# A change to a kernel

A Trainium2 kernel in raw Bass. Each change is traced through the code before it is run; then its result is given, and at the end why.

## The inputs

From the reference program:

~~~python
D_MODEL = 1024
BATCH = 1
SEQ = 256
DEPTH = 2
D_MIX = D_MODEL
SSD_INNER = D_MODEL // 2
SSD_HEAD_DIM = 64
SSD_HEADS = SSD_INNER // SSD_HEAD_DIM
SSD_GROUPS = 2
SSD_HEADS_PER_GROUP = SSD_HEADS // SSD_GROUPS
SSD_STATE = 64
SSD_CONV = 4
SSD_CHUNK = 128
SSD_CONV_DIM = SSD_INNER + 2 * SSD_GROUPS * SSD_STATE
DT_MIN = 0.001
DT_MAX = 0.1
MLA_HEADS = 4
MLA_Q_RANK = D_MODEL // 4
MLA_KV_RANK = D_MODEL // 8
MLA_NOPE = 64
MLA_ROPE = 32
MLA_V = 64
MLA_OUT = MLA_HEADS * MLA_V
MLA_SCALE = (MLA_NOPE + MLA_ROPE) ** -0.5
MLA_Q_BLOCK = 128
ROPE_THETA = 10000.0
GM_GROUPS = 4
GM_GROUP_DIM = 64
GM_WIDTH = GM_GROUPS * GM_GROUP_DIM
GM_CHUNK = 128
IN_SIZES = (SSD_INNER, SSD_INNER, SSD_GROUPS * SSD_STATE, SSD_GROUPS * SSD_STATE, SSD_HEADS,
            MLA_Q_RANK, MLA_KV_RANK, MLA_ROPE, GM_WIDTH, GM_WIDTH)
D_IN = sum(IN_SIZES)
D_FF = 2816
N_EXPERTS = 8
TOP_K = 2
DN_ALPHA = (2 * DEPTH) ** 0.25
DN_BETA = (8 * DEPTH) ** -0.25
LN_EPS = 1e-5
RMS_EPS = 1e-6
def setup_inputs(seed=0):
    out = dict(first_inputs(seed))
    for name, value in second_inputs(seed + 1).items():
        if name != "x":
            out[name + "_2"] = value
    return out
def setup_inputs(seed=0):
    import zlib
    import numpy as np
    out = dict(_drawn_inputs(seed))
    spreads = {}
    factors = {'ssd_conv_b': 3.813,
     'ssd_d': 4.956,
     'ssd_norm_w': 4.964,
     'mla_q_norm': 8.0,
     'mla_kv_norm': 8.0,
     'gm_ln_g': 8.0,
     'gm_ln_b': 8.0,
     'b_mod_2': 3.017,
     'norm_mix_2': 8.0,
     'moba_q_norm_2': 8.0,
     'moba_k_norm_2': 8.0,
     'moba_out_norm_2': 8.0,
     'diff_q_norm_2': 8.0,
     'diff_k_norm_2': 8.0,
     'diff_lambda_2': 4.617,
     'diff_subln_2': 8.0,
     'norm_ffn_2': 7.094}
    for name, (base, spread) in spreads.items():
        noise = np.random.default_rng([zlib.crc32(name.encode()), seed]).standard_normal(out[name].shape)
        drawn = base * np.exp(spread * noise) if base else spread * noise
        out[name] = __import__('jax').numpy.asarray(drawn.astype(out[name].dtype))
    for name, factor in factors.items():
        out[name] = (out[name] * factor).astype(out[name].dtype)
    return out
~~~

## The kernel

This version passes the check below. Parts that the changes do not touch are left out, as marked.

~~~python
from contextlib import ExitStack, nullcontext
import concourse.bass as bass
from concourse import mybir
F32 = mybir.dt.float32
I32 = mybir.dt.int32
F32R = mybir.dt.float32r
ALU = mybir.AluOpType
ACT = mybir.ActivationFunctionType
AXX = mybir.AxisListType.X
ALPHA = (2 * 2) ** 0.25
LAM_INIT = [0.2, 0.35550906759096926]
MLA_SCALE = 96 ** -0.5
NEG = -1e30
NS = 6
# ... lines 15 to 30 left out
    def wait_ge(self, sem, value):
        return self
    def then_inc(self, sem, by):
        return self
# ... lines 35 to 46 left out
        self.tiles, self.of_key = tiles, {}
        self.start()
    def start(self):
        self.i, self.held = 0, [None] * len(self.tiles)
# ... lines 51 to 53 left out
        before, self.held[b] = self.held[b], key
        self.of_key[key] = self.tiles[b]
        return self.tiles[b], before
    def of(self, *key):
        return self.of_key.get(key, self.tiles[0])
def hybrid_kernel(nc, a, out):
    ctx = ExitStack()
    with ctx:
# ... lines 62 to 76 left out
        hh = sb("hh", [128, 8, 256], F32R)
        XN, xl = sb_over("XN", [128, 2, 1024], "xl")
        YT, yl = sb_over("YT", [128, 8, 256], "yl")
# ... lines 80 to 123 left out
        lam = sb("lam", [128, 2])
        le = sb("le", [128, 4])
        bank = [ctx.enter_context(nc.psum_tensor(f"bank{i}", [128, 512], F32)) for i in range(8)]
        Y = [bank[0:2], bank[2:4]]
        R = Banks(bank[4:8])
        R2 = Banks(bank[1:4])
# ... lines 130 to 194 left out
        def stat(n, *name):
            if name not in columns:
                if column[0] + n > 256:
                    column[0] = 0
                columns[name] = st[:, column[0]:column[0] + n]
                column[0] += n
            return columns[name]
# ... lines 202 to 217 left out
        def block(key, *parts):
            where[key] = len(plan)
            plan.append((key, parts))
# ... lines 221 to 257 left out
        def weave(main, extra, lead=2, tail=1):
# ... lines 259 to 274 left out
        put_blocks(first_win[8:] + rowblocks(("wout", 0), a["w_out"][0]))
        ON_PE = [("mod", 0, 0, 0), ("mod", 0, 1, 0)] + [("mod", 0, 2, p) for p in range(4)]
        WHOLE = [("wout", l, i) for l in range(2) for i in (2, 3)]
        put_blocks(weave(ffn_blocks((("ffn", 0), a["ffn_w1"][0], a["ffn_w3"][0], a["ffn_w2"][0])),
                         mods((1, 2), (4, 0), (4, 1), (2, 0), (2, 1), (2, 2), (3, 0), (3, 1))))
# ... lines 280 to 286 stand in the diff
            put_blocks(weave(ffn_blocks((("ffn2", l), a["w_gate_2"][l], a["w_up_2"][l], a["w_down_2"][l])),
                             mods((5, 2), (6, 0), (6, 1), (6, 2), (7, 0), (7, 1), (7, 2)) if l == 0 else []))
        split = [key for key, _ in plan if key[0] != "mod" and key not in WHOLE]
        turn_of = {key: i for i, key in enumerate(split)}
        moe0, moe1 = turn_of["moe", 0, "w1", 0, 0], turn_of["moe", 7, "w2", 10]
        EARLY = 2
        STAGE = [("win", 0, 1280), ("ffn", 0, "w1", 0, 0), ("win", 1, 1280), ("moe", 0, "w1", 0, 0),
                 ("win2", 0, 6), ("ffn2", 0, "w1", 0, 0), ("win2", 1, 6), ("ffn2", 1, "w1", 0, 0)]
# ... lines 295 to 328 left out
        main, many, few = Signals("main"), Signals("many"), Signals("few")
# ... lines 330 to 338 left out
        def at(*name):
            if counting[0]:
                return main.act.sem, 0
            return when[name]
# ... lines 343 to 361 left out
        def ahead(i, look=2):
            for k in range(i + 2, i + look + 1):
                if k >= len(split) or (split[k][0:2] != split[i][0:2] and split[k][0] in ("win", "ffn", "win2", "ffn2", "moe")):
                    return min(k - 1, len(split) - 1)
            return min(i + look, len(split) - 1, moe0 + EARLY - 1 if i < moe0 else len(split))
        def tensor_program(pe):
            R.start()
            def psum(*key):
                ps, before = R.take(key)
                if before is not None:
                    pe.wait_ge(*at("free", *before))
                return ps
            def psum2(*key):
                ps, before = R2.take(key)
                if before is not None:
                    pe.wait_ge(*at("free", *before))
                return ps
            def weights(s, *key):
                i = turn_of[key]
                pe.wait_ge(*at("lo", home(s, i), i))
                return tile_of(i)
            def product(ps, xh, xl, wh, wl, first, last):
                pe.matmul(ps, xh, wh, start=first, stop=False)
                pe.matmul(ps, xh, wl, start=False, stop=False)
                return pe.matmul(ps, xl, wh, start=False, stop=last)
            def gemv(key):
# ... lines 388 to 396 left out
                x.then_inc(*main.prod(("mod used", m, j, p)))
            def first_gate(p):
# ... lines 399 to 409 left out
                x.then_inc(*main.prod(("mod used", 0, 2, p)))
# ... lines 411 to 428 left out
            def summed(place):
                for m, j in sums.get(place, []):
                    if (m, j) == (0, 2):
                        continue
                    v = sums_at(m, j)[0]
                    if j < 2:
                        ps = psum("sum", m, j)
                        pe.wait_ge(*at("acc", m, j))
                        for i in range(8):
                            x = pe.matmul(ps[:, i:i + 1], v[:, 128 * i:128 * i + 128], ones[:, 0:1], start=True, stop=True)
                        x.then_inc(*main.small(("sum", m, j)))
                    else:
                        pe.wait_ge(*at("acc", m, j))
                        for h in range(2):
                            ps = psum("gatesum", m, h)
                            x = pe.matmul(ps[:, :], ones, v[:, 512 * h:512 * h + 512], start=True, stop=True)
                            x.then_inc(*main.small(("gatesum", m, h), ("sum", m, j)))
            def to_features(key, src, ready, steps=range(4)):
                ban = {}
                for t in range(2):
                    for name in ready[t]:
                        pe.wait_ge(*at(*name))
                    for kk in steps:
                        if t == 0:
                            ban[kk] = psum(*key, kk)
                        for i in range(2):
                            kc = 2 * kk + i
# ... lines 456 to 470 stand in the diff
                    kc, z = 2 * i + k, slice(128 * t, 128 * t + 128)
                    for h in range(2):
                        c = slice(1024 * k + 512 * h, 1024 * k + 512 * h + 512)
                        x = product(Y[t][h][:, :], hh[:, kc, z], yl[:, kc, z], wh[:, c], wl[:, c], first and k == 0, last and k == 1)
                return x
            def last_blocks(name, l, *blocks):
# ... lines 477 to 494 stand in the diff
                    for n in ("w1", "w3"):
                        up(s, key, g, n, m, G == 0 and n == "w1")
                    if G:
                        before, b = groups[G - 1]
                        last = G == len(groups) - 1
                        for i in results_of(b)[:1 if last else 2]:
                            down(s, before, i, range(2), y_free[before])
                last_down(s, key)
            def up(s, key, g, n, m, fresh):
# ... lines 504 to 507 left out
                for k in halves_of(g):
                    wh, wl = weights(s, *key, n, g, k)
                    wh, wl = (w[:, :].rearrange("p (k c) -> p k c", k=steps) for w in (wh, wl))
# ... lines 511 to 517 left out
                    x.then_inc(*s.prod(("use", s.part, (*key, n, g, k)), (s.part, *key, "up", g, n)))
            def down(s, key, i, tiles, y_free):
                if key[0] != "moe" and 0 in tiles:
                    summed(turn_of[(*key, "w2", i)])
                wh, wl = weights(s, *key, "w2", i)
# ... lines 523 to 526 left out
                for t in tiles:
# ... lines 528 to 534 left out
                    if t:
                        x.then_inc(*s.prod((s.part, *key, "down", i, 1), ("use", s.part, (*key, "w2", i))))
                    elif i == 10:
                        x.then_inc(*s.prod((s.part, *key, "down", i, 0)))
            def last_down(s, key):
# ... lines 540 to 542 left out
                for t in range(2):
                    for hf in range(2):
                        for i in (9, 10):
                            wh, wl = weights(s, *key, "w2", i)
# ... lines 547 to 556 left out
                            if names:
                                x.then_inc(*s.prod(*names))
            def attention(A, heads):
# ... lines 560 to 592 left out
            def mixer1(l, m):
# ... lines 594 to 599 left out
                def token_block(c0, n):
                    summed(turn_of["win", l, c0])
                    wh, wl = weights(main, "win", l, c0)
                    wh, wl = (w[:, 0:8 * n].rearrange("p (k c) -> p k c", k=8) for w in (wh, wl))
# ... lines 604 to 609 left out
                    x.then_inc(*main.prod((*M, "token", c0), ("use", "main", ("win", l, c0))))
                def feature_block(c0):
                    summed(turn_of["win", l, c0])
                    wh, wl = weights(main, "win", l, c0)
                    wh, wl = (w[:, 0:2048].rearrange("p (k c) -> p k c", k=8) for w in (wh, wl))
# ... lines 615 to 721 left out
                def whole_block(i, y_free, first):
# ... lines 723 to 733 left out
                    x.then_inc(*main.prod(("use", "main", key)))
# ... lines 735 to 774 left out
                whole_block(2, [(*M, "mla")] + [("free", *key) for key in R2.held if key], True)
                R2.start()
                whole_block(3, [], False)
                to_features((*M, "yT"), YK, [[(*M, "ssd")]] * 2, range(2))
                last_blocks("wout", l, 0, 1)
# ... lines 780 to 798 stand in the diff
                        if kk == 0:
                            pe.wait_ge(*at(*M, "roped", gi))
                        for j in range(4):
# ... lines 802 to 835 stand in the diff
                ps = psum("router")
                pe.wait_ge(*at("router weights"))
                for kc in range(8):
                    if kc % 2 == 0:
                        pe.wait_ge(*at("h", 3, kc // 2))
                    x = product(ps[0:8, 0:256], rth[:, kc, :], rtl[:, kc, :], hh[:, kc, :], hl[:, kc, :], kc == 0, kc == 7)
                x.then_inc(*main.small(("router",)))
                ps = psum("router turned")
# ... lines 844 to 864 left out
            def moe_all():
                y_free = {("moe", e): [("r", 2, t, h) if e == 0 else ("many", e - 1, "kept", t, h) for t in range(2) for h in range(2)] for e in range(8)}
                swiglu(many, [("moe", e) for e in range(8)], 3, y_free)
            def moe_picked():
# ... lines 869 to 896 left out
                def up(G, n):
                    e, g = divmod(G, 6)
                    ps, steps, c = psum("up", G, n), 8 // len(halves_of(g)), 256 * len(results_of(g))
                    for k in halves_of(g):
                        wh, wl = weights(s, "moe", e, n, g, k)
                        for q in range(steps):
# ... lines 903 to 906 left out
                            if kc == 3 and steps == 4:
                                x.then_inc(*s.prod(("use", "few", ("moe", e, n, g, k))))
                            if kc == 3 and n == "w1" and G:
                                turn(G - 1)
                    x.then_inc(*s.prod(("few", "up", G, n), ("use", "few", ("moe", e, n, g, k))))
                def down(G):
# ... lines 913 to 916 left out
                    for i in results_of(g):
                        wh, wl = weights(s, "moe", e, "w2", i)
# ... lines 919 to 924 left out
                        x.then_inc(*s.prod(("few", "down", G), ("use", "few", ("moe", e, "w2", i))))
# ... lines 926 to 1016 left out
        def mla_heads(l):
            M = ("m1", l)
            return [dict(qk=[(qTm[:, h, :], kTm[:, h, :])], v=lambda t, h=h: Vtok[:, t, h, :], out=lambda t, h=h: ov1[:, t, h, :],
                         w=[(*M, nm, hp) for nm in ("qT", "kT") for hp in range(2)] if h == 0 else [], wv=[]) for h in range(4)]
        def qk(gi, h):
            return QK[64 * (h % 2):64 * (h % 2) + 64, gi, h // 2, :]
        def moba_heads(l):
# ... lines 1024 to 1036 stand in the diff
            n = 4 if A[-1] == "mla" else 8
            return stat(2 * n, *A, "sums").rearrange("p (t h) -> p t h", t=2)[:, :, i]
        def scalar_program(act):
            done, roots = [0], {}
            def high_halves(s, upto):
                while done[0] <= upto:
                    i = done[0]
                    n = where[split[i]]
                    act.wait_ge(*at("arrived", n))
                    if i >= NH:
                        j = i - NH
                        if moe0 <= j <= moe1 < i:
                            act.wait_ge(*at("drained", 0))
                        else:
                            act.wait_ge(*at("use", used_in(s, j), split[j]))
                    z = 1344 if split[i][0] == "win" and split[i][2] == 2048 else SLOT
                    act.activation(ring_hi[i % NH][:, 0:z], ring[n % NS][:, 0:z], ACT.Copy).then_inc(*s.hi(("hi", home(s, i), i)))
                    done[0] += 1
            def sd(name, ss):
                act.wait_ge(*at(*name, "var"))
                act.activation(ss, ss, ACT.Sqrt).then_inc(*main.act((*name, "sd")))
            def summed(place):
                for m, j in sums.get(place, []):
                    if j == 2:
                        for h in range(2):
                            act.wait_ge(*at("gatesum", m, h))
                            if h == 0 and m >= NG:
                                act.wait_ge(*at("r", m - NG, 1, 1))
                            ps = R2.of("gatesum", 0, h) if m == 0 else R.of("gatesum", m, h)
                            act.activation(gate[m % NG][:, 512 * h:512 * h + 512], ps[:, :], ACT.Identity, bias=(ones[:, 0:1] if m < 4 else 0.0)).then_inc(
                                *main.act(("gate", m, h), ("free", "gatesum", m, h)))
# ... lines 1068 to 1072 left out
            def together(m):
                if m in TOGETHER:
                    act.wait_ge(*at("sum", m, 1))
                    act.activation(both[:, :], R.of("together", m)[:, 0:16], ACT.Copy).then_inc(*main.act(("sums", m), ("free", "together", m)))
# ... lines 1077 to 1081 left out
            def rms_rows(m, ready):
                roots_next()
                ss = stat(4, "rms", m)
                for t in range(2):
                    for h in range(2):
                        c = slice(512 * h, 512 * h + 512)
                        act.wait_ge(*at(*ready(t, h)))
                        act.activation(XN[:, t, c], X[:, t, c], ACT.Square, accum_out=ss[:, 2 * t + h:2 * t + h + 1]).then_inc(*main.act(("rms", m, t)))
                    sd(("rms", m, t), ss[:, 2 * t:2 * t + 1])
                together(m)
            def modulated(m):
                for odd in (1, 3):
# ... lines 1094 to 1101 left out
                    for kk in (odd - 1, odd):
                        act.wait_ge(*at("hT", m, 2 * kk + 1))
                        act.activation(hh[:, 2 * kk:2 * kk + 2, :], hT[:, 2 * kk:2 * kk + 2, :], ACT.Copy).then_inc(*main.act(("hh", m, kk)))
            def mixed(M, steps, scale):
                for kk in steps:
# ... lines 1107 to 1116 left out
                    act.activation(hh[:, 2 * kk:2 * kk + 2, :], YT[:, 2 * kk:2 * kk + 2, :], ACT.Copy).then_inc(*main.act((*M, "yh", kk)))
            def swiglu(s, *keys):
                groups = [(key, g) for key in keys for g in range(6)]
                for G, (key, g) in enumerate(groups):
# ... lines 1121 to 1136 left out
                    for h in range(len(results_of(g))):
                        act.wait_ge(*at(s.part, *key, "su", g, h))
                        act.activation(fuh[g % 2][:, 2 * h:2 * h + 2, :], fu[g % 2][:, 2 * h:2 * h + 2, :], ACT.Copy).then_inc(*s.act((s.part, *key, "uh", g, h)))
# ... lines 1140 to 1146 left out
            def attention(A, heads, scale):
                n = len(heads)
                for i in range(n + 3):
                    if 0 <= i - 2 < n:
                        act.wait_ge(*at(*A, "turned", i - 2))
                        ps = R.of(*A, "turn", i - 2)
                        act.activation(Ps[:, (i - 2) % 2, :], ps[:, 0:384], ACT.Copy).then_inc(*main.act((*A, "probsT", i - 2), ("free", *A, "turn", i - 2)))
                    if 0 <= i - 3 < n and "lam" in heads[i - 3]:
                        act.wait_ge(*main.act.last())
                        act.wait_ge(*at(*A, "values", i - 3))
                        ps, r, ss = R.of(*A, "values", i - 3), stat(4, *A, "r", i - 3), stat(8, *A, "ss")
# ... lines 1158 to 1172 left out
            def mixer1(l, m):
# ... lines 1174 to 1203 left out
                def latents():
                    act.wait_ge(*main.act.last())
                    for c0, n, s0 in ((8, 256, 88), (264, 128, 90)):
                        for t in range(2):
                            x = act.activation(PT[:, 2896 + 256 * t:2896 + 256 * t + n], P1[:, t, c0:c0 + n], ACT.Square, accum_out=sstat[:, s0 + t:s0 + t + 1])
                            x.then_inc(*main.act((*M, "lat squares")))
# ... lines 1210 to 1223 left out
                def latents_projected():
                    for t in range(2):
                        act.wait_ge(*at(*M, "q", t))
                        ps = R.of(*M, "q", t)
                        act.activation(Qtok[:, t, :, :], ps[:, 0:384].rearrange("p (h c) -> p h c", h=4), ACT.Copy).then_inc(
# ... lines 1229 to 1231 left out
                        act.activation(Ktok[:, t, :, 0:64], kvv[:, :, 0:64], ACT.Copy).then_inc(*main.act())
                        act.activation(Vtok[:, t, :, :], kvv[:, :, 64:128], ACT.Copy).then_inc(*main.act((*M, "kv tokens"), ("free", *M, "kv", t)))
                def heads_turned():
                    for nm, dst in (("qT", qTm), ("kT", kTm)):
                        act.wait_ge(*at(*M, nm, "turned", 1))
                        act.activation(dst[:, 2:4, :], R.of(*M, nm, 1)[0:96, :].rearrange("p (h c) -> p h c", h=2), ACT.Copy).then_inc(
                            *main.act((*M, nm, 1), ("free", *M, nm, 1)))
                def squares():
                    ss = stat(4, *M, "ssd")
                    act.wait_ge(*at(*M, "gated y"))
                    for t in range(2):
                        for g in range(2):
                            c = slice(256 * g, 256 * g + 256)
                            x = act.activation(xdt[:, t, c], xtok[:, t, c], ACT.Square, accum_out=ss[:, 2 * t + g:2 * t + g + 1])
                    x.then_inc(*main.act((*M, "ssd squares")))
# ... lines 1247 to 1262 left out
                def decays():
                    act.wait_ge(*at(*M, "ds"))
                    act.activation(stat(8, *M, "ds"), stat(8, *M, "ds"), ACT.Exp).then_inc(*main.act((*M, "eds")))
                    act.activation(stat(8, *M, "ecs"), stat(24, *M, "cs")[:, 8:16], ACT.Exp).then_inc(*main.act((*M, "ecs")))
                def contents():
                    for g in range(2):
                        act.wait_ge(*at(*M, "cb", g))
                        ps = R2.of(*M, "cb", g)
                        act.activation(cb[:, g, :, :], ps[:, 0:256].rearrange("p (c l) -> p c l", c=2), ACT.Copy).then_inc(*main.act((*M, "cbs", g), ("free", *M, "cb", g)))
# ... lines 1272 to 1275 left out
                def inputs_turned():
                    for t in range(2):
                        act.wait_ge(*at(*M, "xt turned", t))
                        act.activation(xtok[:, t, :], R2.of(*M, "xt", t)[:, :], ACT.Copy).then_inc(*main.act((*M, "xtok", t), ("free", *M, "xt", t)))
                    act.wait_ge(*at(*M, "bt turned"))
                    act.activation(btok[:, :], R2.of(*M, "bt")[:, 0:128], ACT.Copy).then_inc(*main.act((*M, "btok"), ("free", *M, "bt")))
                def states():
                    act.wait_ge(*at(*M, "state"))
                    act.activation(S0[:, :], R2.of(*M, "state")[:, 0:256], ACT.Copy).then_inc(*main.act((*M, "S0"), ("free", *M, "state")))
                def scale(kc):
                    return pA[:, pc + 30 + kc:pc + 31 + kc]
                def out_block(i):
                    high_halves(main, ahead(turn_of["wout", l, i]))
                    summed(turn_of["wout", l, i])
# ... lines 1290 to 1322 left out
                sd((*M, "ssd"), stat(4, *M, "ssd"))
                mixed(M, range(2), scale)
                out_block(0)
                out_block(1)
            def mixer2(l, m):
                M = ("m2", l)
                def project(i, dst, *waits):
                    summed(turn_of["win2", l, i])
                    high_halves(main, ahead(turn_of["win2", l, i]))
# ... lines 1332 to 1338 stand in the diff
                    if gi < 2:
                        act.wait_ge(*at(*M, "roped", gi + 2))
                    s3 = qsq[:, 1024 * (gi % 2):1024 * (gi % 2) + 1024].rearrange("p (t c) -> p t c", t=2)
                    act.activation(s3, GB[:, gi % 2, :, :], ACT.Square).then_inc(*main.act((*M, "squares", gi)))
                def turn_group(gi):
                    act.wait_ge(*at(*M, "group turned", gi, 1))
                    act.activation(QK[:, gi, 2:4, :], R.of(*M, "group", gi, 1)[:, :].rearrange("p (k c) -> p k c", k=2), ACT.Copy).then_inc(
                        *main.act((*M, "group", gi, 1), ("free", *M, "group", gi, 1)))
                def gb(gi, k):
# ... lines 1348 to 1353 stand in the diff
                    act.wait_ge(*at(*M, "moba", "o", 4 * half + 3))
                    act.activation(half_of(XNf[:, 0:1024], half), YK[:, :, 256 * half:256 * half + 256], ACT.Square).then_inc(*main.act((*M, "moba squares", half)))
                def scale(kc):
                    return pB[:, 18 * l + 16:18 * l + 17]
                def out_block(i):
                    summed(turn_of["wout2", l, i])
                    high_halves(main, ahead(turn_of["wout2", l, i]))
                project(6, gb(2, 0))
                project(7, gb(2, 1))
                squares(2)
# ... lines 1364 to 1410 stand in the diff
                sd((*M, "moba", 0), stat(8, *M, "moba ss", 0))
                next(moba)
                half_squares(1)
# ... lines 1414 to 1420 stand in the diff
                act.wait_ge(*at("few", "gathered", 0, 0))
                for k in range(4):
                    x = act.activation(hg[0][:, k, :], R.of("gather", 0, 0)[:, 128 * k:128 * k + 128], ACT.Identity, bias=cols[:, 3, k:k + 1], scale=cols[:, 3, 8 + k:9 + k])
                x.then_inc(*main.act(("free", "gather", 0, 0)))
                act.wait_ge(*main.act.last())
                for half in range(2):
# ... lines 1427 to 1429 left out
                    act.activation(hgh[0][:, z, :], hg[0][:, z, :], ACT.Copy).then_inc(*main.act(("few", "hgh", 0, half)))
            def moe_all():
                swiglu(many, *[("moe", e) for e in range(8)])
            def moe_picked():
# ... lines 1434 to 1444 left out
                def high_rows(e, half):
# ... lines 1446 to 1448 left out
                    act.activation(hgh[e % 3][:, z, :], hg[e % 3][:, z, :], ACT.Copy).then_inc(*s.act(("few", "hgh", e, half)))
                def places_turned(e):
# ... lines 1451 to 1453 left out
                    act.activation(GT[:, e % 2, :], R.of("places turned", e)[:, 0:256], ACT.Copy).then_inc(*s.act(("few", "GT", e), ("free", "places turned", e)))
                def results(e):
# ... lines 1456 to 1458 left out
                    for h in range(2):
                        z = slice(512 * h, 512 * h + 512)
                        act.activation(yh[:, z], Y[e % 2][h][:, :], ACT.Copy).then_inc(*s.act(("few", "yh", e, h)))
                def turn(G):
# ... lines 1463 to 1466 left out
                    act.activation(uhf[:, 512 * (G % 2):512 * (G % 2) + c], R.of("u", G)[:, 0:c], ACT.Copy).then_inc(*s.act(("few", "uh", G)))
                def group(G):
# ... lines 1469 to 1482 left out
                    if G == 0:
                        act.activation(xh, XN[:, :, :], ACT.Copy).then_inc(*s.act(("few", "xh")))
# ... lines 1485 to 1583 left out
        def vector_program(dve):
# ... lines 1585 to 1587 left out
            def settled():
                dve.wait_ge(*vec.last())
# ... lines 1590 to 1613 left out
            def summed(place):
                for m, j in sums.get(place, []):
                    while ("mod", m, j, 3) in mods_left:
                        gemv(mods_left.pop(0))
                    if m == 0 and j < 2:
                        first_columns(j)
                        continue
                    if j == 2:
                        continue
                    dve.wait_ge(*at("sum", m, j))
                    columns_of(m, j, R.of("sum", m, j))
                    main.vec.when["free", "sum", m, j] = main.vec.last()
# ... lines 1626 to 1657 left out
            def rstd(name, ss, n, eps):
                settled()
                dve.tensor_scalar(ss, ss, 1.0 / n, eps, ALU.mult, ALU.add).then_inc(*vec((*name, "var")))
                dve.wait_ge(*at(*name, "sd"))
                dve.reciprocal(ss, ss).then_inc(*vec())
# ... lines 1663 to 1684 left out
            def mean_square(m, t):
                ss = stat(4, "rms", m)
# ... lines 1687 to 1690 left out
            def scaled(m, t):
                ss = stat(4, "rms", m)
# ... lines 1693 to 1798 left out
            def attention(A, heads, scale):
# ... lines 1800 to 1826 left out
                        dve.tensor_tensor(h["dst"], R.of(*A, "values", i - 3)[:, 0:128].rearrange("p (t d) -> p t d", t=2), bc(r.unsqueeze(2), [128, 2, 64]), ALU.mult).then_inc(
                            *vec((*A, "o", i - 3), ("free", *A, "values", i - 3)))
# ... lines 1829 to 1835 left out
                dve.scalar_tensor_tensor(q, r[:, 2:4], head["lam"], ssum[:, 0:2], ALU.mult, ALU.mult).then_inc(*vec())
# ... lines 1837 to 1847 left out
            def mixer1(l, m):
# ... lines 1849 to 1853 left out
                def block(name, i):
                    low_halves(main, ahead(turn_of[name, l, i]))
                    summed(turn_of[name, l, i])
# ... lines 1857 to 1948 left out
                def decays():
                    dve.wait_ge(*at(*M, "cs"))
                    dve.tensor_copy(cs(), R2.of(*M, "cs")[:, 0:24]).then_inc(*vec(("free", *M, "cs")))
# ... lines 1952 to 2005 left out
                def outputs():
# ... lines 2007 to 2009 left out
                    ss = stat(4, *M, "ssd")
                    dve.wait_ge(*at(*M, "ssd squares"))
                    rstd((*M, "ssd"), ss, 256, 1e-6)
                    settled()
                    dve.tensor_tensor(YK[:, :, 0:512].rearrange("p t (g d) -> p t g d", g=2), xtok[:, :, :].rearrange("p t (g d) -> p t g d", g=2),
                                      bc(ss.rearrange("p (t g) -> p t g", t=2).unsqueeze(3), [128, 2, 2, 256]), ALU.mult).then_inc(*vec((*M, "ssd")))
# ... lines 2016 to 2062 left out
                block("wout", 1)
            def mixer2(l, m):
                M = ("m2", l)
                def block(name, i):
                    summed(turn_of[name, l, i])
                    low_halves(main, ahead(turn_of[name, l, i]))
                def sums_of_squares(gi):
                    sq = qsq[:, 1024 * (gi % 2):1024 * (gi % 2) + 1024].rearrange("p (t h d) -> p t h d", t=2, h=8)
# ... lines 2071 to 2080 stand in the diff
                    for t in range(2):
                        x = dve.tensor_tensor(x4[:, t], x4[:, t], bc(nrm[:, l, gi, :].unsqueeze(1), [128, 8, 64]), ALU.mult)
                    x.then_inc(*vec())
                    settled()
                    if l == 0 and gi == 2:
                        dve.wait_ge(*at("sines"))
                    tmp = qsq[:, 1024 * (gi % 2):1024 * (gi % 2) + 512].rearrange("p (j t h d) -> p j t h d", j=4, t=2, h=8)
# ... lines 2088 to 2090 left out
                def turn_group(gi):
                    dve.wait_ge(*at(*M, "group turned", gi, 0))
                    dve.tensor_copy(QK[:, gi, 0:2, :], R.of(*M, "group", gi, 0)[:, :].rearrange("p (k c) -> p k c", k=2)).then_inc(
                        *vec((*M, "group", gi, 0), ("free", *M, "group", gi, 0)))
                def half_normed(half):
                    ss = stat(8, *M, "moba ss", half)
                    dve.wait_ge(*at(*M, "moba squares", half))
                    dve.tensor_reduce(ss.rearrange("p (t h) -> p t h", t=2), half_of(XNf[:, 0:1024], half).rearrange("p t (h d) -> p t h d", h=4), AXX, ALU.add).then_inc(*vec())
# ... lines 2099 to 2101 left out
                    dve.tensor_tensor(y4, y4, bc(ss.rearrange("p (t h) -> p t h", t=2).unsqueeze(3), [128, 2, 4, 64]), ALU.mult).then_inc(*vec((*M, "moba", half)))
                def diff_variance():
                    ss = stat(8, *M, "diff", "ss")
                    dve.wait_ge(*at(*M, "diff", "o", 3))
                    dve.tensor_scalar(ss, ss, 1.0 / 128, 1e-6, ALU.mult, ALU.add).then_inc(*vec((*M, "diff", "var")))
                def diff_normed():
                    ss = stat(8, *M, "diff", "ss")
                    dve.wait_ge(*at(*M, "diff", "sd"))
                    dve.reciprocal(ss, ss).then_inc(*vec())
                    settled()
                    y4 = YK[:, :, 512:1024].rearrange("p t (h d) -> p t h d", h=4)
                    dve.tensor_tensor(y4, y4, bc(ss.rearrange("p (t h) -> p t h", t=2).unsqueeze(3), [128, 2, 4, 128]), ALU.mult).then_inc(*vec((*M, "diff")))
                def evac(dst, src):
                    return dve.tensor_scalar(dst, src, pB[:, 18 * l + 17:18 * l + 18], 1.0 - LAM_INIT[l], ALU.mult, ALU.mult)
                block("win2", 6)
                block("win2", 7)
                sums_of_squares(2)
# ... lines 2119 to 2167 stand in the diff
                def b8(v):
                    return bc(v.unsqueeze(2), [128, 2, 8])
                io = bc(iota8.unsqueeze(1), [128, 2, 8])
                def top(vm, oh):
                    settled()
# ... lines 2173 to 2184 left out
                dve.tensor_copy(lg, R.of("router turned")[:, 0:16].rearrange("p (t c) -> p t c", t=2)).then_inc(*vec(("free", "router turned")))
# ... lines 2186 to 2196 left out
                dve.tensor_tensor(posm, ps[:, 0:16].rearrange("p (t c) -> p t c", t=2), picked, ALU.mult).then_inc(*vec(("free", "places")))
# ... lines 2198 to 2208 left out
                dve.reciprocal(rv1, rv1).then_inc(*vec())
# ... lines 2210 to 2233 left out
            def moe_picked():
# ... lines 2235 to 2258 left out
                def results(e):
                    for h in range(2):
                        z = slice(512 * h, 512 * h + 512)
                        dve.wait_ge(*at("few", "yh", e, h))
                        dve.tensor_tensor(ylo[:, z], Y[e % 2][h][:, :], yh[:, z].bitcast(F32), ALU.subtract).then_inc(*s.vec(("few", "y", e, h)))
# ... lines 2264 to 2269 left out
                def group(G):
# ... lines 2271 to 2552 left out
        def sync_program(sp):
# ... lines 2554 to 2563 left out
            first, last = where["moe", 0, "w1", 0, 0] + NS, where["moe", 7, "w2", 10] + NS
# ... lines 2565 to 2665 left out
~~~

## The check

Each version is built for the chip and then run in the instruction-level simulator with its race detector on. The run must end, and the outputs must be finite and agree with the reference within bounds. A version can fail by a data race, a semaphore race, a deadlock, NaN or inf, wrong values, a read of memory that it has not written, or a refusal by the build. The simulator fills memory that was never written with NaN and refuses most reads of bytes that still belong to an earlier tile.

## Change 1, to the kernel above

~~~diff
--- before.py
+++ after.py
@@ -280,7 +280,7 @@
         put_blocks(weave(win_blocks(1) + rowblocks(("wout", 1), a["w_out"][1]), mods((3, 2))))
         put_blocks(weave(ffn_blocks(*[(("moe", x), a["moe_w1"][0, x], a["moe_w3"][0, x], a["moe_w2"][0, x]) for x in range(8)]), mods((4, 2)), 6, 6))
         IN_MOE = [(4, 2)]
-        WIN2 = [6, 7, 8, 9, 10, 11, 0, 1, 2, 3, 4, 5]
+        WIN2 = [6, 7, 8, 9, 0, 1, 2, 3, 10, 11, 4, 5]
         for l in range(2):
             win2 = [(("win2", l, i), (kview(8, 256), krows(a["w_in_2"][l][:, 256 * i:256 * i + 256]))) for i in WIN2]
             put_blocks(weave(win2, mods((5, 0), (5, 1)) if l == 0 else []) + rowblocks(("wout2", l), a["w_out_2"][l]))
@@ -456,15 +456,16 @@
                             x = pe.transpose(ban[kk][:, 256 * i + 128 * t:256 * i + 128 * t + 128], src[:, t, 128 * kc:128 * kc + 128], ident)
                         if t:
                             x.then_inc(*main.turn((*key, "turned", kk)))
-            def out_block(name, l, i, y_free, first):
-                summed(turn_of[name, l, i])
-                pe.wait_ge(*at("y", name, l, i))
-                if first:
-                    for z in y_free:
-                        pe.wait_ge(*at(*z))
-                for t in range(2):
+            def out_block(name, l, i, y_free, first, tiles):
+                if 0 in tiles:
+                    summed(turn_of[name, l, i])
+                    pe.wait_ge(*at("y", name, l, i))
+                for z in y_free:
+                    pe.wait_ge(*at(*z))
+                for t in tiles:
                     x = out_products(name, l, i, t, first, False)
-                x.then_inc(*main.prod(("use", "main", (name, l, i))))
+                if 1 in tiles:
+                    x.then_inc(*main.prod(("use", "main", (name, l, i))))
             def out_products(name, l, i, t, first, last):
                 wh, wl = weights(main, name, l, i)
                 for k in range(2):
@@ -477,18 +478,17 @@
                 for i in blocks:
                     summed(turn_of[name, l, i])
                 for t in range(2):
-                    for h in range(2):
-                        for i in blocks:
-                            if t == 0 and h == 0:
-                                pe.wait_ge(*at("y", name, l, i))
-                            wh, wl = weights(main, name, l, i)
-                            for k in range(2):
-                                kc, z, c = 2 * i + k, slice(128 * t, 128 * t + 128), slice(1024 * k + 512 * h, 1024 * k + 512 * h + 512)
-                                x = product(Y[t][h][:, :], hh[:, kc, z], yl[:, kc, z], wh[:, c], wl[:, c], False, i == blocks[-1] and k == 1)
-                            if i == blocks[-1]:
-                                x.then_inc(*main.prod(("Y", name, l, t, h), *([("use", "main", (name, l, i))] if t and h else [])))
-                            elif t and h:
-                                x.then_inc(*main.prod(("use", "main", (name, l, i))))
+                    for h, i in ([(h, i) for i in blocks for h in range(2)] if t == 0 else [(h, i) for h in range(2) for i in blocks]):
+                        if t == 0 and h == 0:
+                            pe.wait_ge(*at("y", name, l, i))
+                        wh, wl = weights(main, name, l, i)
+                        for k in range(2):
+                            kc, z, c = 2 * i + k, slice(128 * t, 128 * t + 128), slice(1024 * k + 512 * h, 1024 * k + 512 * h + 512)
+                            x = product(Y[t][h][:, :], hh[:, kc, z], yl[:, kc, z], wh[:, c], wl[:, c], False, i == blocks[-1] and k == 1)
+                        if i == blocks[-1]:
+                            x.then_inc(*main.prod(("Y", name, l, t, h), *([("use", "main", (name, l, i))] if t and h else [])))
+                        elif t and h:
+                            x.then_inc(*main.prod(("use", "main", (name, l, i))))
             def swiglu(s, keys, m, y_free):
                 groups = [(key, g) for key in keys for g in range(6)]
                 for G, (key, g) in enumerate(groups):
@@ -780,19 +780,22 @@
             def mixer2(l, m):
                 M = ("m2", l)
                 fresh = [True]
-                def project(i):
-                    summed(turn_of["win2", l, i])
+                def project(i, tiles=range(2)):
+                    if 0 in tiles:
+                        summed(turn_of["win2", l, i])
+                        psum2(*M, "proj", i)
                     wh, wl = weights(main, "win2", l, i)
                     wh, wl = (w[:, :].rearrange("p (k c) -> p k c", k=8) for w in (wh, wl))
-                    ps = psum(*M, "proj", i)
-                    for t in range(2):
+                    ps = R2.of(*M, "proj", i)
+                    for t in tiles:
                         z = slice(128 * t, 128 * t + 128)
                         for kc in range(8):
                             if fresh[0] and kc % 2 == 0:
                                 pe.wait_ge(*at("h", m, kc // 2))
                                 fresh[0] = kc < 6
                             x = product(ps[:, 256 * t:256 * t + 256], hh[:, kc, z], hl[:, kc, z], wh[:, kc, :], wl[:, kc, :], kc == 0, kc == 7)
-                    x.then_inc(*main.prod((*M, "proj", i), ("use", "main", ("win2", l, i))))
+                    if 1 in tiles:
+                        x.then_inc(*main.prod((*M, "proj", i), ("use", "main", ("win2", l, i))))
                 def turn_group(gi):
                     for kk in range(2):
                         ps = psum(*M, "group", gi, kk)
@@ -802,34 +805,53 @@
                             k, t = 2 * kk + j // 2, j % 2
                             x = pe.transpose(ps[:, 128 * j:128 * j + 128], GB[:, gi % 2, t, 128 * k:128 * k + 128], ident)
                         x.then_inc(*main.turn((*M, "group turned", gi, kk)))
-                for i in (6, 7, 8, 9, 10):
+                R2.start()
+                for i in (6, 7, 8, 9):
                     project(i)
                 turn_group(2)
-                project(11)
+                project(0)
+                project(1)
                 turn_group(3)
                 diff = attention((*M, "diff"), diff_heads(l))
-                for i in range(4):
-                    next(diff)
-                    project(i)
+                moba = attention((*M, "moba"), moba_heads(l))
                 next(diff)
+                project(2, (0,))
+                next(diff)
+                project(2, (1,))
+                project(3, (0,))
+                next(diff)
+                project(3, (1,))
+                project(10)
                 turn_group(0)
-                project(4)
                 next(diff)
-                project(5)
+                project(11, (0,))
+                next(diff)
+                project(11, (1,))
+                next(diff)
+                project(4, (0,))
                 turn_group(1)
                 next(diff)
-                moba = attention((*M, "moba"), moba_heads(l))
-                next(moba)
-                next(moba)
+                project(4, (1,))
+                next(moba)
+                project(5, (0,))
+                next(moba)
+                project(5, (1,))
                 next(moba)
                 to_features((*M, "yT"), YK, [[(*M, "diff")]] * 2, range(2, 4))
                 next(moba)
                 next(moba)
-                out_block("wout2", l, 2, [], True)
-                for i in range(5, 11):
-                    next(moba)
+                out_block("wout2", l, 2, [("free", *key) for key in R2.held if key], True, (0,))
+                R2.start()
+                next(moba)
+                out_block("wout2", l, 2, [], True, (1,))
+                next(moba)
+                next(moba)
+                out_block("wout2", l, 3, [], False, (0,))
+                next(moba)
+                next(moba)
+                next(moba)
                 to_features((*M, "yT"), YK, [[(*M, "moba", 0)]] * 2, (0,))
-                out_block("wout2", l, 3, [], False)
+                out_block("wout2", l, 3, [], False, (1,))
                 to_features((*M, "yT"), YK, [[(*M, "moba", 1)]] * 2, (1,))
                 last_blocks("wout2", l, 0, 1)
             def router():
@@ -1024,13 +1046,13 @@
             M = ("m2", l)
             return [dict(qk=[(qk(0, h), qk(1, h))], v=lambda t, h=h: VT[:, t, 64 * h:64 * h + 64], n=64, dst=YK[:, :, 64 * h:64 * h + 64],
                          w=[(*M, "group", g, h // 4) for g in range(2)] if h % 4 == 0 else [],
-                         wv=[(*M, "v", j) for j in range(2)] if h == 0 else []) for h in range(8)]
+                         wv=[(*M, "v", h // 4)] if h % 4 == 0 else []) for h in range(8)]
         def diff_heads(l):
             M = ("m2", l)
             return [dict(qk=[(qk(2, 2 * h), qk(3, 2 * h)), (qk(2, 2 * h + 1), qk(3, 2 * h + 1))],
                          v=lambda t, h=h: VT[:, t, 512 + 128 * h:640 + 128 * h], n=128, dst=YK[:, :, 512 + 128 * h:640 + 128 * h],
                          w=[(*M, "group", g, h // 2) for g in (2, 3)] if h % 2 == 0 else [],
-                         wv=[(*M, "v", j) for j in (2, 3)] if h == 0 else [], lam=lam[:, l:l + 1]) for h in range(4)]
+                         wv=[(*M, "v", 2 + h // 2)] if h % 2 == 0 else [], lam=lam[:, l:l + 1]) for h in range(4)]
         def sums_of(A, i, c):
             if A[-1] == "diff":
                 return stat(4, *A, "sum", i)[:, 2 * c:2 * c + 2]
@@ -1332,7 +1354,7 @@
                     act.wait_ge(*at(*M, "proj", i))
                     for z in waits:
                         act.wait_ge(*at(*z))
-                    act.activation(dst, R.of(*M, "proj", i)[:, :].rearrange("p (t c) -> p t c", t=2), ACT.Copy).then_inc(
+                    act.activation(dst, R2.of(*M, "proj", i)[:, :].rearrange("p (t c) -> p t c", t=2), ACT.Copy).then_inc(
                         *main.act((*M, "projected", i), ("free", *M, "proj", i)))
                 def squares(gi):
                     act.wait_ge(*main.act.last())
@@ -1348,6 +1370,8 @@
                     return GB[:, gi % 2, :, 256 * k:256 * k + 256]
                 def vt(j):
                     return VT[:, :, 256 * j:256 * j + 256]
+                def halves_for(i):
+                    high_halves(main, ahead(turn_of["win2", l, i]))
                 def values_in(j):
                     main.act.when[(*M, "v", j)] = main.act.last()
                 def half_squares(half):
@@ -1364,47 +1388,53 @@
                 sd((*M, "qk", 2), stat(16, *M, "qk", 2))
                 project(8, gb(3, 0))
                 project(9, gb(3, 1))
+                turn_group(2)
                 squares(3)
                 sd((*M, "qk", 3), stat(16, *M, "qk", 3))
-                project(10, vt(2))
-                values_in(2)
-                turn_group(2)
-                project(11, vt(3))
-                values_in(3)
+                project(0, gb(0, 0), (*M, "group turned", 2, 1))
+                project(1, gb(0, 1))
                 turn_group(3)
+                squares(0)
+                sd((*M, "qk", 0), stat(16, *M, "qk", 0))
                 diff = attention((*M, "diff"), diff_heads(l), 0.125)
+                moba = attention((*M, "moba"), moba_heads(l), 0.125)
                 next(diff)
-                project(0, gb(0, 0), (*M, "group turned", 2, 1))
+                halves_for(2)
                 next(diff)
-                project(1, gb(0, 1))
-                squares(0)
-                next(diff)
-                sd((*M, "qk", 0), stat(16, *M, "qk", 0))
                 project(2, gb(1, 0), (*M, "group turned", 3, 1))
+                halves_for(3)
                 next(diff)
                 project(3, gb(1, 1))
                 squares(1)
+                project(10, vt(2))
+                values_in(2)
+                turn_group(0)
                 next(diff)
-                turn_group(0)
+                next(diff)
                 sd((*M, "qk", 1), stat(16, *M, "qk", 1))
-                project(4, vt(0))
-                values_in(0)
+                project(11, vt(3))
+                values_in(3)
                 next(diff)
-                project(5, vt(1))
-                values_in(1)
                 turn_group(1)
                 next(diff)
                 sd((*M, "diff"), stat(8, *M, "diff", "ss"))
-                moba = attention((*M, "moba"), moba_heads(l), 0.125)
-                next(moba)
-                next(moba)
-                next(moba)
+                project(4, vt(0))
+                values_in(0)
+                next(moba)
+                halves_for(5)
+                next(moba)
+                next(moba)
+                project(5, vt(1))
+                values_in(1)
                 mixed(M, range(2, 4), scale)
                 next(moba)
                 next(moba)
                 out_block(2)
-                for i in range(5, 9):
-                    next(moba)
+                next(moba)
+                next(moba)
+                next(moba)
+                out_block(3)
+                next(moba)
                 roots_next()
                 half_squares(0)
                 next(moba)
@@ -1414,7 +1444,6 @@
                 mixed(M, range(1), scale)
                 sd((*M, "moba", 1), stat(8, *M, "moba ss", 1))
                 mixed(M, range(1, 2), scale)
-                out_block(3)
                 out_block(0)
                 out_block(1)
             def first_rows():
@@ -2071,10 +2100,16 @@
                     ss = stat(16, *M, "qk", gi)
                     dve.wait_ge(*at(*M, "squares", gi))
                     dve.tensor_reduce(ss.rearrange("p (t h) -> p t h", t=2), sq, AXX, ALU.add).then_inc(*vec())
+                    variance(gi)
+                def variance(gi):
+                    ss = stat(16, *M, "qk", gi)
+                    settled()
+                    dve.tensor_scalar(ss, ss, 1.0 / 64, 1e-6, ALU.mult, ALU.add).then_inc(*vec((*M, "qk", gi, "var")))
                 def normed(gi):
                     ss = stat(16, *M, "qk", gi)
                     x4 = GB[:, gi % 2, :, :].rearrange("p t (h d) -> p t h d", h=8)
-                    rstd((*M, "qk", gi), ss, 64, 1e-6)
+                    dve.wait_ge(*at(*M, "qk", gi, "sd"))
+                    dve.reciprocal(ss, ss).then_inc(*vec())
                     settled()
                     dve.tensor_tensor(x4, x4, bc(ss.rearrange("p (t h) -> p t h", t=2).unsqueeze(3), [128, 2, 8, 64]), ALU.mult).then_inc(*vec())
                     settled()
@@ -2119,49 +2154,52 @@
                 normed(2)
                 block("win2", 8)
                 block("win2", 9)
+                turn_group(2)
                 sums_of_squares(3)
                 normed(3)
-                block("win2", 10)
-                turn_group(2)
-                block("win2", 11)
+                block("win2", 0)
+                block("win2", 1)
                 turn_group(3)
+                sums_of_squares(0)
                 diff = attention((*M, "diff"), diff_heads(l), 0.125)
+                moba = attention((*M, "moba"), moba_heads(l), 0.125)
                 next(diff)
-                block("win2", 0)
-                next(diff)
-                block("win2", 1)
-                sums_of_squares(0)
+                block("win2", 2)
                 next(diff)
                 normed(0)
-                block("win2", 2)
+                block("win2", 3)
                 next(diff)
-                block("win2", 3)
+                turn_group(0)
                 sums_of_squares(1)
                 next(diff)
-                turn_group(0)
+                block("win2", 10)
+                next(diff)
                 normed(1)
-                block("win2", 4)
+                block("win2", 11)
                 next(diff)
-                block("win2", 5)
                 turn_group(1)
                 next(diff)
                 diff_variance()
-                moba = attention((*M, "moba"), moba_heads(l), 0.125)
+                block("win2", 4)
                 next(moba)
                 diff_normed()
+                block("win2", 5)
                 next(moba)
                 next(moba)
                 mixed(M, range(2, 4), "wout2", l, evac)
                 next(moba)
                 next(moba)
                 block("wout2", 2)
-                for i in range(5, 10):
-                    next(moba)
+                next(moba)
+                next(moba)
+                next(moba)
+                block("wout2", 3)
+                next(moba)
+                next(moba)
                 half_normed(0)
                 next(moba)
                 half_normed(1)
                 mixed(M, range(2), "wout2", l, evac)
-                block("wout2", 3)
                 block("wout2", 0)
                 block("wout2", 1)
             def router():
~~~

### Trace

1. Hunks in order.
- `WIN2`: streaming order of the `win2` input blocks, for both `l`, becomes 6,7,8,9,0,1,2,3,10,11,4,5.
- `out_block`: takes `tiles`; the `use` increment comes only with tile 1.
- `last_blocks`: for t=0 the loops run block-outer; Y banks 0 to 3.
- `project` (PE): PSUM moves from `R` (banks 4 to 7) to `R2` (banks 1 to 3), split by tile.
- PE schedule of `mixer2`: reordered, with `R2.start()` twice.
- Heads: `wv` now names one `v` part per half of the heads.
- Act: `R2.of`, `halves_for`, new order of `project`, `turn_group`, `out_block`.
- Vector: `variance` is split from `normed`; new order.

2. R2 rotation. `R2 = Banks(bank[1:4])`, and `R2.start()` clears the cursor. Takes: 6→bank1, 7→2, 8→3, 9→1, 0→2, 1→3, 2→1, 3→2, 10→3, 11→1, 4→2, 5→3. From the fourth on, `psum2` waits `("free", ...)`, which act sets with `*main.act((*M, "projected", i), ("free", *M, "proj", i))`. For p11 the earlier holder is 2, evacuated after act's second `next(diff)`; for p4 it is 3, and for p5 it is 10. Each evacuation stands in act's program before the corresponding need.

3. The first three takes have no earlier holder, yet banks 1 to 3 are Y banks of the previous sublayer. Can block 6 overwrite an unread Y? The first product waits `at("h", m, 0)`. That feature tile comes from normalised X of both token tiles, hence after every Y addition. The wait precedes all the writes in order, so it closes for all three.

4. Return to Y. `out_block("wout2", l, 2, [("free", *key) for key in R2.held if key], True, (0,))` is evaluated with held = 11, 4, 5. The wait covers banks 1, 2, 3; bank 0 has no R2 use. Tile 1 comes later on the same queue, and `start` is True at k=0 for each of its own banks. Block 3 uses False, so it accumulates. The Trainium skill's PSUM page says a starting matmul clears bits over its whole bank; Y[0][0..1] and Y[1][0..1] are four separate banks, so nothing is cleared wrongly.

5. Within a projection bank, t=0 uses columns 0:256 and t=1 256:512. The second `start` clears bits, not data, and t=0 has finished accumulating. Other work between the tiles uses banks 4 to 7. Act reads only after `if 1 in tiles: x.then_inc`. No read overlaps tile 1.

6. `last_blocks`, t=0: order (h0,i0),(h1,i0),(h0,i1),(h1,i1). The `y` wait is met at h=0 for each block before its h=1 product. `("Y", ..., h)` is posted at the last block, h0 then h1, and `use` is untouched in t=1. Mixer 1 also calls this; the same holds.

7. Generator counts. With `range(n + 3)`, diff needs 7 and moba 11. PE diff: 1, p2(0), 2, p2(1), p3(0), 3, p3(1), p10, turn 0, 4, p11(0), 5, p11(1), 6, p4(0), turn 1, 7. Act and vector also total 7. PE moba: 3+2+1+2+3 = 11. Act: 3+2+3+1 and the two in its unchanged tail = 11. Vector: 10 before `half_normed(0)`, plus one = 11.

8. Values. Does head 0 of diff read `VT` before p10? Act's loop evacuates values `i - 3` at stage i and `probsT` `i - 2`. If PE issues values at stage i for head i-3, head 0 falls in the fourth `next`. PE p10 and act's `project(10, vt(2))` both precede that. Head 2 is in the sixth; p11 ends before it and act's `project(11, vt(3))` follows act's fifth. Moba head 4 is in the eighth, and p5 is finished after the second on PE and the third on act. Each `wv` names the part holding its heads: diff heads 0,1 are columns 512:768 = part 2, heads 2,3 part 3; moba heads 0 to 3 part 0. PE's attention body is left out.

9. GB and qsq slots. Slot 0 holds group 2, then 0. Act's `project(0, gb(0, 0), (*M, "group turned", 2, 1))` waits for the last transpose, and `squares(0)` waits `roped 2` before reusing qsq half 0. `project(2, gb(1, 0), (*M, "group turned", 3, 1))` does the same for slot 1. Closed.

10. `variance`: `settled()` waits for the reduction before `tensor_scalar` on `ss`. The Trainium skill's VectorE page warns that a same-engine read-after-write needs such a wait. It posts `(*M, "qk", gi, "var")`, exactly what `sd` waits for; `normed` waits `"sd"`, takes the reciprocal, and settles before the multiply. Group 0: vector's squares sum precedes diff, act's `sd` precedes diff, and `normed(0)` comes before vector's third `next`; PE needs `roped 0` only before its fourth.

11. R rotation with fewer takes, assuming turn, values, scores in each stage. About group 0: turn0, scores2 (two banks), g00, g01 (after turn0), turn1 (after the first of scores2), values0 (after the second), scores3 (two banks, after g00 and g01), turn2 (after turn1). Vector and act both run `turn_group(0)` before their fourth `next`. Group 1 follows turn2 and values1. No cycle shows.

12. Modulation sums at a place: PE's `summed` for 10 comes before its fourth `next`, vector's `block("win2", 10)` after its fourth. Can the `sum` bank be held across? If a sum sat exactly at block 10, values0 would wait for that bank while vector might wait for scores3. `weave(win2, mods((5, 0), (5, 1)))` spreads eight parts over twelve blocks with lead 2 and tail 1, so the two ends would fall near positions 6 to 7 and 10 to 11. At block 3 vector's turn is before its third `next`, matching PE. At 11 the bank returns at values2, after vector's fifth; at 4 it returns after vector's seventh. The body of `weave` and the map `sums` are left out, so a risk remains.

13. Weight halves. `halves_for(2)` reaches block 10, `halves_for(3)` block 11, and vector's `block("win2", 2)` and `block("win2", 3)` do the low parts. `halves_for(5)` reaches the second wout2 block if wout2 streams as 2,3,0,1. `out_block(3)` on act then runs two further and waits for use of index i-NH. With NH = 3 that is wout2 block 2, used after PE's sixth moba `next`: met. With NH = 2 it would be block 3 itself, whose tile 1 stands behind `to_features` of `("moba", 0)`, and that needs act's later `half_squares(0)`. NH is in a left-out line; a lookahead of 2 fits three or more slots.

14. hh reuse. Act's `mixed(M, range(2, 4), scale)` overwrites hh[:, 4:8]. The last hh reader among projections is p5 tile 1, and act has just waited `proj 5` in `project(5, vt(1))`. The later `mixed` for steps 0 and 1 touches chunks 0 to 3, while out blocks 2 and 3 read 4 to 7. Closed. `yl` overlays YT by the same chunks.

15. Weighing. No printed line gives a certain fault. The riskiest new access is Y being written over R2's banks, closed by the `("free", *key)` list of step 4. What remains is possible deadlock through the unseen ring depth or sum placement. The forecast is a pass.

Verdict before the run: it passes the check (chance of passing: 77 in 100).

### Result

The version passed the check. It also gave the right result on a Trainium2 chip.

## Why change 1 passed

A near version failed with a data race:

~~~text
RaceCondition: Single-core race (core 0)
WRITE(hh) without proper synchronization with prior op READ(hh) which is PE instruction #7260, but this WRITE is only synchronized with PE instructions through #7239.
Prior Instruction I-30353 :  PE Matmult out=[dt.float32@bank3_set+256:[[512, 128], [1, 256]]] in=[dt.float32r@ring_lo0_49_set+1024:[[2048, 128], [1, 256]], dt.float32r@hh_set+1152:[[2048, 128], [1, 128]]] start_tensor_calc=False stop_tensor_calc=False tile_size=(128, 128) tile_position=(0, 0) 
[cut]
~~~

From that version to this one:

~~~diff
--- before.py
+++ after.py
@@ -836,7 +836,7 @@
                 project(5, (0,))
                 next(moba)
+                project(5, (1,))
+                next(moba)
                 to_features((*M, "yT"), YK, [[(*M, "diff")]] * 2, range(2, 4))
-                next(moba)
-                project(5, (1,))
                 next(moba)
                 next(moba)
@@ -1424,8 +1424,8 @@
                 halves_for(5)
                 next(moba)
-                mixed(M, range(2, 4), scale)
                 next(moba)
                 project(5, vt(1))
                 values_in(1)
+                mixed(M, range(2, 4), scale)
                 next(moba)
                 next(moba)
@@ -2186,6 +2186,6 @@
                 block("win2", 5)
                 next(moba)
+                next(moba)
                 mixed(M, range(2, 4), "wout2", l, evac)
-                next(moba)
                 next(moba)
                 next(moba)
~~~

The tight place is `hh`. Projections read all eight chunks of it, and act's `mixed(M, range(2, 4), scale)` overwrites `hh[:, 4:8]` for the output blocks. In this version act first runs `project(5, vt(1))`, which waits `at(*M, "proj", i)`. PE posts that name only under `if 1 in tiles:`, after the last product of tile 1. PE also runs `project(5, (1,))` before `to_features`.

The near version had both the other way round. PE turned the diff results first and projected tile 1 afterwards, and act called `mixed` before `project(5, vt(1))`. The turned results therefore said nothing about tile 1.

The message fits. `bank3_set+256` is the tile 1 half of bank 3, where block 5 lands. `hh_set+1152` is 4·256 + 128, so chunk 4, token tile 1. The write was synchronised only through PE #7239, while the read is #7260. The message does not name the writer; act's copy into `hh` in `mixed` is the likely one. The rule is in the message: a write needs synchronisation with the earlier read. The PE and act hunks of the near diff supply that order.

The trace in hindsight. The forecast was right. Step 14 decided it: it names p5 tile 1 as the last projection reader of `hh` and act's wait for `proj 5` as what closes it, and the near version's message confirms both. Step 15 ranked the Y banks first, but the near version broke at `hh`. Recounted: seven and eleven `next` calls on each engine, bank 3 for block 5, held keys 11, 4, 5.

Step 8 assumed PE's values stage, step 12 the spread of `weave`, step 13 NH and the wout2 order, and step 14 the `yl` overlay; those lines are left out. The pass settles that neither the ring depth nor the sum places deadlock here.

To carry over. When a projection is split by tile and its halves are moved among other work, check that the overwrite of its input buffer waits on the signal of the last half or of a later PE product or transpose, not on a signal posted between the halves.
